# Rescheduling of the two-level matrix products (output projection and FFN down projection): shared operand tiles, deferred accumulator work, run boundaries, prefetch points and the early FFN count

A Trainium2 kernel in Tile, reviewed for correctness before it was run.

## The reference

~~~python
import jax, jax.numpy as jnp
from jax import lax
import numpy as np
D_MODEL = 2048
BATCH = 1
SEQ = 512
DEPTH = 1
A_HEAD_DIM = 128
A_WIDTH = D_MODEL // 2
A_HEADS = A_WIDTH // A_HEAD_DIM
A_CHUNK = 64
B_HEAD_DIM = 128
B_WIDTH = D_MODEL // 2
B_HEADS = B_WIDTH // B_HEAD_DIM
Q_BLOCK = 128
D_FF = -(-(8 * D_MODEL) // (3 * 256)) * 256
N_IN = 4 * A_WIDTH + 3 * B_WIDTH + B_HEADS + 2 * D_MODEL
RMS_EPS = 1e-6
kernel_name = "hgrn2_fox_gated_parallel_sandwich_block"
def _in_split_points():
    sizes = [A_WIDTH] * 4 + [B_WIDTH] * 3 + [B_HEADS, D_MODEL, D_MODEL]
    return [int(v) for v in np.cumsum(sizes)[:-1]]
def rms_norm(x, w):
    xf = x.astype(jnp.float32)
    y = xf * lax.rsqrt(jnp.mean(xf * xf, axis=-1, keepdims=True) + RMS_EPS)
    return (y * w.astype(jnp.float32)).astype(x.dtype)
def hgrn2_mixer(q, f_logit, i, g, lb, norm_w):
    B, S, _ = q.shape
    H, D, C = A_HEADS, A_HEAD_DIM, A_CHUNK
    z = f_logit.astype(jnp.float32)
    lb = lb.astype(jnp.float32)
    log_f = jnp.log(lb + (1.0 - lb) * jax.nn.sigmoid(z))
    k = (1.0 - lb) * jax.nn.sigmoid(-z)
    def to_chunks(t):
        return t.astype(jnp.float32).reshape(B, S // C, C, H, D).transpose(1, 0, 3, 2, 4)
    causal = jnp.tril(jnp.ones((C, C), dtype=bool))[None, None, :, :, None]
    def step(state, inp):
        qc, kc, vc, gc = inp
        b = jnp.cumsum(gc, axis=2)
        o_inter = jnp.einsum('bhtk,bhkv->bhtv', qc * jnp.exp(b), state)
        diff = jnp.where(causal, b[:, :, :, None, :] - b[:, :, None, :, :], -jnp.inf)
        scores = jnp.einsum('bhtsk,bhsk->bhts', qc[:, :, :, None, :] * jnp.exp(diff), kc)
        o_intra = jnp.einsum('bhts,bhsv->bhtv', scores, vc)
        b_last = b[:, :, -1:, :]
        k_dec = kc * jnp.exp(b_last - b)
        new_state = jnp.exp(b_last[:, :, 0, :])[..., None] * state + jnp.einsum('bhsk,bhsv->bhkv', k_dec, vc)
        return new_state, o_inter + o_intra
    state0 = jnp.zeros((B, H, D, D), jnp.float32)
    _, o = lax.scan(step, state0, (to_chunks(q), to_chunks(k), to_chunks(i), to_chunks(log_f)))
    o = o.transpose(1, 0, 3, 2, 4).reshape(B, S, H, D)
    o = rms_norm(o, norm_w) * jax.nn.silu(g.astype(jnp.float32).reshape(B, S, H, D))
    return o.reshape(B, S, A_WIDTH).astype(q.dtype)
def fox_mixer(q, k, v, f_logit):
    B, S, _ = q.shape
    H, D, Qb = B_HEADS, B_HEAD_DIM, Q_BLOCK
    n_blk = S // Qb
    qh = q.reshape(B, S, H, D).transpose(0, 2, 1, 3) * (D ** -0.5)
    kh = k.reshape(B, S, H, D).transpose(0, 2, 1, 3)
    vh = v.reshape(B, S, H, D).transpose(0, 2, 1, 3)
    cum = jnp.cumsum(jax.nn.log_sigmoid(f_logit.astype(jnp.float32)), axis=1).transpose(0, 2, 1)
    q_blocks = qh.reshape(B, H, n_blk, Qb, D).transpose(2, 0, 1, 3, 4)
    c_blocks = cum.reshape(B, H, n_blk, Qb).transpose(2, 0, 1, 3)
    pos_k = jnp.arange(S)
    def block(args):
        idx, q_blk, c_blk = args
        pos_q = idx * Qb + jnp.arange(Qb)
        s = jnp.einsum('bhqd,bhkd->bhqk', q_blk, kh).astype(jnp.float32)
        s = s + c_blk[..., None] - cum[:, :, None, :]
        s = jnp.where((pos_q[:, None] >= pos_k[None, :])[None, None], s, -jnp.inf)
        p = jax.nn.softmax(s, axis=-1)
        return jnp.einsum('bhqk,bhkd->bhqd', p.astype(vh.dtype), vh)
    out = lax.map(block, (jnp.arange(n_blk), q_blocks, c_blocks))
    return out.transpose(1, 0, 3, 2, 4).reshape(B, S, B_WIDTH)
def setup_inputs(seed: int = 0) -> dict:
    key = jax.random.key(seed)
    ks = jax.random.split(key, 14)
    f32 = jnp.float32
    def dense(k, fan_in, fan_out):
        return jax.random.normal(k, (DEPTH, fan_in, fan_out), f32) * fan_in ** -0.5
    def gain(k, n):
        return 1.0 + 0.02 * jax.random.normal(k, (DEPTH, n), f32)
    return {
        "x": jax.random.normal(ks[0], (BATCH, SEQ, D_MODEL), f32),
        "w_in": dense(ks[1], D_MODEL, N_IN),
        "b_fox_f": 0.1 * jax.random.normal(ks[2], (DEPTH, B_HEADS), f32),
        "hgrn_lb_logits": jax.random.normal(ks[3], (DEPTH + 1, A_WIDTH), f32),
        "hgrn_norm_w": gain(ks[4], A_HEAD_DIM),
        "w_up_a": dense(ks[5], A_WIDTH, D_MODEL),
        "w_up_b": dense(ks[6], B_WIDTH, D_MODEL),
        "w_o": dense(ks[7], D_MODEL, D_MODEL),
        "norm_mix_pre": gain(ks[8], D_MODEL),
        "norm_mix_post": gain(ks[9], D_MODEL),
        "norm_ffn_pre": gain(ks[10], D_MODEL),
        "norm_ffn_post": gain(ks[11], D_MODEL),
        "w_ffn_in": dense(ks[12], D_MODEL, 2 * D_FF),
        "w_ffn_down": dense(ks[13], D_FF, D_MODEL),
    }
def reference(x, w_in, b_fox_f, hgrn_lb_logits, hgrn_norm_w, w_up_a, w_up_b, w_o,
              norm_mix_pre, norm_mix_post, norm_ffn_pre, norm_ffn_post, w_ffn_in, w_ffn_down):
    split_points = _in_split_points()
    lb_table = jnp.cumsum(jax.nn.softmax(hgrn_lb_logits.astype(jnp.float32), axis=0), axis=0)
    for l in range(DEPTH):
        h = rms_norm(x, norm_mix_pre[l])
        proj = h @ w_in[l]
        a_q, a_f, a_i, a_g, b_q, b_k, b_v, b_f, g_a, g_b = jnp.split(proj, split_points, axis=-1)
        y_a = hgrn2_mixer(a_q, a_f, a_i, a_g, lb_table[l], hgrn_norm_w[l]) @ w_up_a[l]
        y_b = fox_mixer(b_q, b_k, b_v, b_f + b_fox_f[l]) @ w_up_b[l]
        merged = jax.nn.sigmoid(g_a) * y_a + jax.nn.sigmoid(g_b) * y_b
        x = x + rms_norm(merged @ w_o[l], norm_mix_post[l])
        h = rms_norm(x, norm_ffn_pre[l])
        gate, up = jnp.split(h @ w_ffn_in[l], 2, axis=-1)
        x = x + rms_norm((jax.nn.silu(gate) * up) @ w_ffn_down[l], norm_ffn_post[l])
    return x
_drawn_inputs = setup_inputs
def setup_inputs(seed=0):
    import zlib
    import numpy as np
    out = dict(_drawn_inputs(seed))
    spreads = {}
    factors = {'b_fox_f': 3.012,
     'hgrn_norm_w': 5.039,
     'norm_mix_post': 3.387,
     'norm_ffn_pre': 3.452,
     'norm_ffn_post': 5.033}
    for name, (base, spread) in spreads.items():
        noise = np.random.default_rng([zlib.crc32(name.encode()), seed]).standard_normal(out[name].shape)
        drawn = base * np.exp(spread * noise) if base else spread * noise
        out[name] = __import__('jax').numpy.asarray(drawn.astype(out[name].dtype))
    for name, factor in factors.items():
        out[name] = (out[name] * factor).astype(out[name].dtype)
    return out
~~~

## The kernel before

This version passed the check below.

Parts that the change does not touch are left out, as marked.

~~~python
from contextlib import ExitStack
import concourse.bass as bass
import concourse.tile as tile
from concourse import mybir
from concourse.masks import make_identity
from concourse._compat import with_exitstack
F32 = mybir.dt.float32
F32R = mybir.dt.float32r
U32 = mybir.dt.uint32
AF = mybir.ActivationFunctionType
ALU = mybir.AluOpType
AX = mybir.AxisListType
P = 128
D = 2048
S = 512
KD = D // P
AW = 1024
BW = 1024
H = 8
DFF = 5632
KF = DFF // P
NT = S // P
EPS = 1e-6
LEVELS = (64, 32, 16, 8, 4, 2, 1)
NBIG = 37
NHEAD = 6
NRAWX = 3
NJ0 = 6
NX = 16
NRAW = 3
NHALF = 10
AHEAD = 3
LOAD_AHEAD = 9
XAHEAD = 2
GATE_AHEAD = 5
TAIL = 2
LOAD_ITEMS = 3
SPLIT_ITEMS = 2
@with_exitstack
def block_kernel(ctx: ExitStack, tc: tile.TileContext, x, w_in, b_fox_f, hgrn_lb_logits, hgrn_norm_w,
                 w_up_a, w_up_b, w_o, norm_mix_pre, norm_mix_post, norm_ffn_pre, norm_ffn_post,
                 w_ffn_in, w_ffn_down, out):
    nc = tc.nc
    x = x[0]
    out = out[0]
    w_in, w_up_a, w_up_b, w_o = w_in[0], w_up_a[0], w_up_b[0], w_o[0]
    w_ffn_in, w_ffn_down = w_ffn_in[0], w_ffn_down[0]
    const = ctx.enter_context(tc.tile_pool(name="const", bufs=1))
    wp = ctx.enter_context(tc.tile_pool(name="wp", bufs=NRAW))
    bigp = ctx.enter_context(tc.tile_pool(name="bigp", bufs=NBIG))
    smallp = ctx.enter_context(tc.tile_pool(name="smallp", bufs=4))
    dramp = ctx.enter_context(tc.tile_pool(name="dramp", bufs=1, space=bass.MemoryType.DRAM))
    def big(name, dtype=F32, shape=(P, S)):
        return bigp.tile(list(shape), dtype, tag="big", name=name, bufs=NBIG)
    def wide(name, dtype=F32, shape=(P, 1024)):
        return bigp.tile(list(shape), dtype, tag="wide", name=name, bufs=NX)
    top = {}
    top["ctx"] = ExitStack()
    headp = top["ctx"].enter_context(tc.tile_pool(name="headp", bufs=1))
    psum = {}
    def banks_split(n_acc, n_mix):
# ... lines 62 to 65 left out
        for key, bufs in (("acc", n_acc), ("mix", n_mix)):
            if bufs:
                psum[key] = psum["ctx"].enter_context(
                    tc.tile_pool(name=f"{key}{n}", bufs=bufs, space=bass.MemoryType.PSUM))
    def bank(name, shape=(P, S), kind="mix"):
        return psum[kind].tile(list(shape), F32, tag="ps", name=name)
    banks_split(6, 2)
    seq = []
    def cols(w, c0, kt):
        for k0 in range(0, kt, 8):
            seq.append([((0, 1024), 8, w[k0 * P : (k0 + 8) * P, c0 : c0 + P])])
    for k in range(KD):
        r = w_in[k * P : (k + 1) * P, :]
        seq.append([((0, 256), 1, r[:, 0:256]), ((256, 512), 1, r[:, AW : AW + 256]),
                    ((512, 640), 1, r[:, 2 * AW : 2 * AW + P]), ((640, 768), 1, r[:, 3 * AW : 3 * AW + P])])
    cols(w_in, 2 * AW + P, KD)
# ... lines 82 to 100 left out
    def wpart(name):
        return wp.tile([P, 1024], F32R, tag="wpart", name=name, bufs=NHALF)
    def make_w(i):
        if i in made or i >= len(seq):
            return
        raw = wp.tile([P, 1024], F32, tag="wraw", name=f"wr{i}")
# ... lines 107 to 120 left out
    def next_w():
# ... lines 122 to 125 left out
        return made.pop(i)
    def mm3(ps, wh, wl, xh, xl, first, last):
        nc.tensor.matmul(ps, lhsT=wh, rhs=xl, start=first, stop=False)
        nc.tensor.matmul(ps, lhsT=wh, rhs=xh, start=False, stop=False)
        nc.tensor.matmul(ps, lhsT=wl, rhs=xh, start=False, stop=last)
    def mm3t(ps, wh, wl, xh, xl, first, last):
        nc.tensor.matmul(ps, lhsT=xl, rhs=wh, start=first, stop=False)
        nc.tensor.matmul(ps, lhsT=xh, rhs=wl, start=False, stop=False)
        nc.tensor.matmul(ps, lhsT=xh, rhs=wh, start=False, stop=last)
    def proj(name, xs, n_k, kind="acc"):
        ps = bank(name, kind=kind)
        for k0 in range(0, n_k, 8):
# ... lines 138 to 148 left out
    ident = const.tile([P, P], F32, name="ident")
    make_identity(nc, ident)
    onesm = const.tile([P, P], F32, name="onesm")
    nc.vector.memset(onesm, 1.0)
    mhalf = const.tile([P, 4], F32, name="mhalf")
    nc.vector.memset(mhalf, -0.5)
    warm = const.tile([P, 4], F32, name="warm")
    nc.scalar.activation(warm, mhalf, AF.Copy)
    def rsqrt_mean(dst, ssq, n):
        w = ssq.shape[-1]
        v = smallp.tile([P, 4], F32, name="rs_v")
# ... lines 160 to 165 left out
    def feature_vectors(name, rows):
# ... lines 167 to 174 left out
        vec = const.tile([P, n], F32, name=name)
# ... lines 176 to 181 left out
    ssq = const.tile([P, NT, KD], F32, name="ssq")
# ... lines 183 to 213 left out
    s4 = smallp.tile([P, NT], F32, name="s4")
    nc.vector.tensor_reduce(s4, ssq, AX.X, ALU.add)
    r4 = smallp.tile([P, NT], F32, name="r4")
    rsqrt_mean(r4, s4, D)
    def token_row(r, name):
# ... lines 219 to 223 left out
        row = headp.tile([P, S], F32, name=name)
# ... lines 225 to 232 left out
    bfox = const.tile([H, 1], F32, name="bfox")
    with nc.allow_non_contiguous_dma(reason="eight values"):
        nc.sync.dma_start(bfox, b_fox_f.rearrange("o h -> h o"))
    lmx = smallp.tile([P, H], F32, name="lmx")
    nc.vector.tensor_tensor(lmx, lg[:, 0, :], lg[:, 1, :], ALU.max)
    le = smallp.tile([P, 2, H], F32, name="le")
# ... lines 239 to 241 left out
    lsum = smallp.tile([P, H], F32, name="lsum")
    nc.vector.tensor_tensor(lsum, le[:, 0, :], le[:, 1, :], ALU.add)
    nc.vector.reciprocal(lsum, lsum)
    lb = const.tile([P, H], F32, name="lb")
    nc.vector.tensor_tensor(lb, le[:, 0, :], lsum, ALU.mult)
    oml = const.tile([P, H], F32, name="oml")
    nc.vector.tensor_scalar(oml, lb, -1.0, 1.0, ALU.mult, ALU.add)
    nc.vector.tensor_scalar_max(lb, lb, 2.0 ** -63)
    chunk0 = headp.tile([P, 256], F32, name="chunk0")
    nc.vector.memset(chunk0, 1.0)
    nc.vector.memset(chunk0.rearrange("p (c t) -> p c t", t=P)[:, :, 0:1], 0.0)
    lmask = [headp.tile([P, 4, 2, 64], F32, name="lmask0"), headp.tile([P, 3, 2, 64], F32, name="lmask1")]
# ... lines 254 to 266 left out
    def paired(a, w):
        return a[:, w * 256 : (w + 1) * 256].rearrange("p (j t) -> p j t", t=P)
    def by_parity(fn, out, *ins):
        fn(paired(out, 0), *[even(a) for a in ins])
        fn(paired(out, 1), *[odd_reversed(a) for a in ins])
# ... lines 272 to 300 left out
    def hgrn_head(h, r):
# ... lines 302 to 365 left out
        for c, i in enumerate((0, 2, 1, 3)):
# ... lines 367 to 370 left out
            if c < NT - 1:
                pu = bank(f"{n}pu{c}", (P, P))
                nc.tensor.matmul(pu, lhsT=kdt[:, cs], rhs=it[:, cs], start=True, stop=True)
                new = smallp.tile([P, P], F32, tag="st", name=f"{n}st{c}", bufs=4)
# ... lines 375 to 382 left out
        ss = smallp.tile([P, NT], F32, name="ss")
        nc.vector.tensor_reduce(ss, sq.rearrange("p (c t) -> p c t", t=P), AX.X, ALU.add)
        rs = smallp.tile([P, NT], F32, name="ars")
# ... lines 386 to 415 left out
    for h in range(2, H):
# ... lines 417 to 419 left out
        running.append(hgrn_head(h, parts[h]))
    def merge(o, tag, add_to, took=None, hook=None):
        gates, res = [], []
        for nn in range(KD + GATE_AHEAD):
# ... lines 424 to 452 left out
    cum = headp.tile([H, S], F32, name="cum")
    nc.vector.memset(fa, 1.0)
    nc.vector.tensor_tensor_scan(cum, fa, fb, 0.0, op0=ALU.mult, op1=ALU.add)
    cumd = dramp.tile([H, S], F32, name="cumd")
# ... lines 457 to 464 left out
    def fox_head(h, r):
# ... lines 466 to 477 left out
        def scores(qb):
# ... lines 479 to 487 left out
            nm = smallp.tile([P, 1], F32, name="nm")
            nc.vector.tensor_reduce(nm, s[:, 0:w], AX.X, ALU.max, negate=True)
            sm = smallp.tile([P, 1], F32, name="sm")
            nc.scalar.activation(s[:, 0:w], s[:, 0:w], AF.Exp, bias=nm, accum_out=sm)
            nc.vector.reciprocal(sm, sm)
            nc.vector.tensor_scalar_mul(s[:, 0:w], s[:, 0:w], sm)
        def turn(qb):
            w = (qb + 1) * P
            ppt = bank(f"{n}pt{qb}")
# ... lines 497 to 514 left out
        values(1)
        turn(2)
        scores(3)
        yield
        values(2)
        turn(3)
        yield
        values(3)
        ob.append(split(po, n + "o"))
        yield
    ob = []
    for h in range(H):
        r = {}
        for part in range(3):
            fox_in(h, part, proj(f"b{part}{h}", xs, KD), r)
            if h == 0 and part == 0:
# ... lines 531 to 533 left out
                cumt = const.tile([P, NT, H], F32, name="cumt")
                nc.vector.tensor_copy(cumt, pct)
            step()
        running.append(fox_head(h, r))
    F, L = slice(0, 512), slice(512, 1024)
    def token_parts(dst, i, x1, x2, order):
        f, s = slice(0, 256), slice(256, 512)
        made = [n for n in order if n[0] == "s"]
        at = {"x11": (x1, 0), "x12": (x2, 0), "x22": (x2, 256)}
        sa, sb = big(f"sa{i}"), big(f"sb{i}")
        for q, n in enumerate(made):
            at[n] = ((sa, sb)[q // 2], q % 2 * 256)
        v = {n: t[:, c : c + 256] for n, (t, c) in at.items()}
        nc.vector.tensor_tensor(v["s1"], x1[:, s], x2[:, s], ALU.add)
        nc.vector.tensor_tensor(v["s3"], x1[:, f], x1[:, s], ALU.subtract)
        nc.vector.tensor_tensor(v["s2"], v["s1"], x1[:, f], ALU.subtract)
        nc.vector.tensor_tensor(v["s4"], x2[:, f], v["s2"], ALU.subtract)
        q = 0
        while q < 7:
            t, c = at[order[q]]
            n = 2 if q < 6 and at[order[q + 1]] == (t, c + 256) else 1
            nc.sync.dma_start(dst[i * P : (i + 1) * P, q * 256 : (q + n) * 256], t[:, c : c + n * 256])
            q += n
    PRODUCTS = {"K1": ("p7", "p3"), "K2": ("p1", "p6"), "K3": ("p5", "p2"), "K4": ("p4",),
                "W1": ("p7", "p6"), "W2": ("p1", "p5"), "W3": ("p4",), "D0": ("p2", "p3"), "D1": ("p2", "p3")}
    X_OF = {"p1": "x11", "p2": "x12", "p3": "s4", "p4": "x22", "p5": "s1", "p6": "s2", "p7": "s3"}
    DOWN_ORDER = ("s3", "s4", "x11", "s2", "s1", "x12", "x22")
    WO_ORDER = ("s3", "s2", "x11", "s1", "x22", "x12", "s4")
    class Rows:
        def __init__(self, name, w, parts, order, items, done, place_t):
            self.name, self.w, self.parts, self.order, self.items, self.done = name, w, parts, order, items, done
            self.place_t = place_t
            self.n_loaded = self.n_split = 0
            self.raw, self.ready, self.t, self.acc = {}, {}, {}, {}
        def new_t(self, i):
            place = self.place_t(i)
            if place == "wide":
                self.t[i] = [(wide(f"{self.name}t{i}"), slice(0, 1024))]
            elif place == "big":
                self.t[i] = [(big(f"{self.name}t{i}_{h}"), slice(h * 512, h * 512 + 512)) for h in range(2)]
            else:
                self.t[i] = dramp.tile([P, 1024], F32, name=f"{self.name}t{i}")
        def load_to(self, n):
            while self.n_loaded < min(n, len(self.items)):
                self.load(self.n_loaded)
                self.n_loaded += 1
        def load(self, n):
            kind, i = self.items[n]
            nm = f"{self.name}{n}"
            k1, k2 = [self.w[k * P : (k + 1) * P, :] for k in (2 * i, 2 * i + 1)]
            w = {"a": k1[:, 0:1024], "b": k1[:, 1024:2048], "c": k2[:, 0:1024], "d": k2[:, 1024:2048]}
            got = {}
            def load_w(which, pool=None):
                if pool is None:
                    r = got[which] = wp.tile([P, 1024], F32, tag="wraw", name=nm + which)
                else:
                    r = got[which] = top["rawx"].tile([P, 1024], F32, tag="wrawx", name=nm + which)
                nc.sync.dma_start(r, w[which])
            if kind in ("K1", "W1"):
                self.new_t(i)
            t = self.t.get(i)
            if kind in ("K1", "W1"):
                if isinstance(t, list):
                    for r, cs in t:
                        nc.sync.dma_start(r, w["b"][:, cs])
                else:
                    got["t"] = top["rawx"].tile([P, 1024], F32, tag="wrawx", name=nm + "t")
                    nc.sync.dma_start(got["t"], w["b"])
                if kind == "K1":
                    load_w("d")
                else:
                    load_w("d", "x")
                    load_w("a")
            elif t is not None and not isinstance(t, list):
                got["t"] = top["rawx"].tile([P, 1024], F32, tag="wrawx", name=nm + "t")
                nc.sync.dma_start(got["t"], t)
            if kind == "K2":
                load_w("a")
            elif kind == "K3":
                load_w("d", "x")
                load_w("c")
            elif kind == "W2":
                load_w("d", "x")
                load_w("a")
            elif kind == "W3" or kind == "K4" and self.late_c(i):
                load_w("c")
            elif kind[0] == "D":
                r = got["cd"] = wp.tile([P, 1024], F32, tag="wraw", name=nm + "cd")
                q = int(kind[1])
                for h in range(2):
                    nc.sync.dma_start(r[:, h * 512 : h * 512 + 512],
                                      k2[:, h * 1024 + q * 512 : h * 1024 + q * 512 + 512])
            names = [X_OF[p] for p in PRODUCTS[kind]]
            c0 = self.order.index(names[0]) * 256
            width = 256 * len(names)
            got["x"] = wide(nm + "x", F32R)
            loads.append(nc.sync.dma_start(got["x"][:, width : 2 * width].bitcast(F32),
                                           self.parts[i * P : (i + 1) * P, c0 : c0 + width]))
            self.raw[n] = got
        def late_c(self, i):
            return i % 2 == 1
        def split_to(self, n):
            while self.n_split < min(n, len(self.items)):
                self.load_to(self.n_split + 1)
                self.split(self.n_split)
                self.n_split += 1
        def split(self, n):
            kind, i = self.items[n]
            nm = f"{self.name}{n}"
            got = self.raw.pop(n)
            tt = nc.vector.tensor_tensor
            def parts_of(src, tag):
                hi, lo = wpart(f"{nm}{tag}h"), wpart(f"{nm}{tag}l")
                for a, cs in src:
                    nc.scalar.activation(hi[:, cs], a, AF.Copy)
                def make_lo():
                    for a, cs in src:
                        tt(lo[:, cs], a, hi[:, cs].bitcast(F32), ALU.subtract)
                return hi, lo, make_lo
            def one(which):
                return [(got[which], slice(0, 1024))]
            def add_t(op, a, reverse=False, to=None):
                for u, cs in t:
                    o = u if to is None else to[:, cs]
                    tt(o, *((a[:, cs], u) if reverse else (u, a[:, cs])), op)
            t = one("t") if "t" in got else self.t.get(i)
            names = PRODUCTS[kind]
            width = 256 * len(names)
            xh, xl = got["x"][:, 0:width], got["x"][:, width : 2 * width]
            nc.scalar.activation(xh, xl.bitcast(F32), AF.Copy)
            w = {}
            if kind == "K1":
                w["p3"] = parts_of(one("d"), "d")
                add_t(ALU.subtract, got["d"], reverse=True)
                w["p7"] = parts_of(t, "t")
            elif kind == "K2":
                w["p1"] = parts_of(one("a"), "a")
                add_t(ALU.add, got["a"])
                w["p6"] = parts_of(t, "t")
            elif kind == "K3":
                w["p2"] = parts_of(one("c"), "c")
                add_t(ALU.subtract, got["d"], reverse=True, to=got["d"])
                w["p5"] = parts_of(one("d"), "d")
                if not self.late_c(i):
                    add_t(ALU.subtract, got["c"])
            elif kind in ("K4", "W3"):
                if "c" in got:
                    add_t(ALU.subtract, got["c"])
                w["p4"] = parts_of(t, "t")
            elif kind == "W1":
                add_t(ALU.subtract, got["d"], reverse=True, to=got["d"])
                w["p7"] = parts_of(one("d"), "d")
                for u, cs in t:
                    tt(u, got["a"][:, cs], got["d"][:, cs], ALU.add)
                w["p6"] = parts_of(t, "t")
            elif kind == "W2":
                w["p1"] = parts_of(one("a"), "a")
                add_t(ALU.subtract, got["d"], reverse=True, to=got["d"])
                w["p5"] = parts_of(one("d"), "d")
            else:
                w["cd"] = parts_of(one("cd"), "c")
            tt(xl, xl.bitcast(F32), xh.bitcast(F32), ALU.subtract)
            for v in w.values():
                v[2]()
            if "t" in got and kind in ("K1", "K2") or "t" in got and kind == "K3" and not self.late_c(i):
                nc.sync.dma_start(self.t[i], got["t"])
            if kind[0] == "D":
                q = int(kind[1])
                h, l, _ = w["cd"]
                wq = {("p2", q): (h[:, F], l[:, F]), ("p3", q): (h[:, L], l[:, L])}
            else:
                wq = {(p, q): (w[p][0][:, (F, L)[q]], w[p][1][:, (F, L)[q]]) for p in names for q in range(2)}
            self.ready[n] = (wq, {p: (xh[:, j * 256 : (j + 1) * 256], xl[:, j * 256 : (j + 1) * 256])
                                  for j, p in enumerate(names)})
        def run(self, kind, tail, rows_first=False, hook=None, after=None):
            ns = [n for n, it in enumerate(self.items) if it[0] == kind]
            n0, n1 = ns[0], ns[-1] + 1
            qs = (int(kind[1]),) if kind[0] == "D" else (0, 1)
            names = sorted(PRODUCTS[kind], key=self.turn.index)
            blocks = [(p, q, t) for p in names for q in qs for t in range(2)]
            banks = {b: bank(f"{self.name}{kind}{b[0]}{b[1]}{b[2]}") for b in blocks}
            def block(b, n):
                p, q, t = b
                w, x = self.ready[n]
                ts_ = slice(t * P, (t + 1) * P)
                mm3t(banks[b], *w[p, q], x[p][0][:, ts_], x[p][1][:, ts_], n == n0, n == n1 - 1)
            for n in range(n0, n1 - tail):
                self.load_to(n + LOAD_ITEMS)
                self.split_to(n + SPLIT_ITEMS)
                for b in blocks:
                    block(b, n)
                if hook is not None:
                    hook(n - n0)
                del self.ready[n]
            self.split_to(n1)
            if rows_first:
                blocks.sort(key=lambda b: b[2])
            for at, b in enumerate(blocks):
                for n in range(n1 - tail, n1):
                    block(b, n)
                self.take(*b, banks[b])
                if at == 1:
                    self.load_to(n1 + 2)
                    self.split_to(n1 + 1)
                    if after is not None:
                        after()
            for n in range(n1 - tail, n1):
                del self.ready[n]
        turn = ("p7", "p3", "p1", "p6", "p2", "p5", "p4")
        def take(self, p, q, t, ps):
            a, nm = self.acc, f"{self.name}{q}{t}"
            add = lambda o, u, v: nc.vector.tensor_tensor(o, u, v, ALU.add)
            key = lambda c: (c, q, t)
            def copy(c):
                a[key(c)] = big(nm + c)
                nc.scalar.activation(a[key(c)], ps, AF.Copy)
            def finish(c, half, n):
                self.done(half, t, 2 * n + q, a.pop(key(c)))
            wo_way = "W1" in [it[0] for it in self.items]
            if p == "p7":
                copy("c21")
            elif p == "p1":
                copy("c11")
                if wo_way:
                    add(a[key("c12")], ps, a[key("c12")])
                    add(a[key("c21")], a[key("c12")], a[key("c21")])
            elif p == "p6":
                if wo_way:
                    copy("c12")
                else:
                    u = big(nm + "u")
                    add(u, ps, a[key("c11")])
                    add(a[key("c12")], a[key("c12")], u)
                    add(a[key("c21")], a[key("c21")], u)
            elif p == "p5":
                a[key("c22")] = big(nm + "c22")
                add(a[key("c22")], ps, a[key("c21")])
                finish("c22", 1, 1)
                add(a[key("c12")], ps, a[key("c12")])
                if not wo_way:
                    finish("c12", 0, 1)
            elif p == "p4":
                nc.vector.tensor_tensor(a[key("c21")], a[key("c21")], ps, ALU.subtract)
                finish("c21", 1, 0)
            elif p == "p2":
                add(a[key("c11")], ps, a[key("c11")])
                finish("c11", 0, 0)
            elif wo_way:
                add(a[key("c12")], ps, a[key("c12")])
                finish("c12", 0, 1)
            else:
                copy("c12")
    def row_vector(name, src):
        tiles = []
        for c in range(4):
            r = big(f"{name}{c}")
            nc.sync.dma_start(r, src[0:1, c * S : (c + 1) * S].to_broadcast([P, S]))
            tiles.append(r)
        return tiles
    n_pairs = KD // 2
    md = dramp.tile([n_pairs * P, 1792], F32, name="md")
    wo = Rows("wo", w_o, md, WO_ORDER, [(kind, i) for kind in ("W1", "W2", "W3", "D0", "D1") for i in range(n_pairs)],
              lambda *a: wo_done(*a), lambda i: "wide")
    def last_hook(nn):
        if nn == KD + 1:
            top["ctx"].close()
            top["ctx"] = ExitStack()
            top["rawx"] = top["ctx"].enter_context(tc.tile_pool(name="rawx", bufs=NRAWX, reuse_waits="tile"))
        if nn == KD + GATE_AHEAD - 1:
            wo.load_to(2)
            wo.split_to(1)
    merge(ob, "b", ma, lambda i, x1, x2: token_parts(md, i, x1, x2, WO_ORDER), last_hook)
    with tc.issue_after(loads[-1].ins):
        wpost = row_vector("wpost", norm_mix_post)
    banks_split(8, 0)
    psum["mix"] = psum["acc"]
    x1d = dramp.tile([S, D], F32, name="x1d")
    mo, xr, diag = {}, {}, {}
    so_ = const.tile([P, NT, 4], F32, name="so")
    s2_ = const.tile([P, NT, 4], F32, name="s2")
    def load_rows(t):
        with tc.issue_after(loads[-1].ins):
            for c in range(4):
                xr[t, c] = big(f"xr{t}_{c}")
                nc.sync.dma_start(xr[t, c], x[t * P : (t + 1) * P, c * S : (c + 1) * S])
    def wo_done(half, t, c, ps):
        t = 2 * half + t
        mo[t, c] = big(f"mo{t}_{c}")
        nc.vector.tensor_tensor(mo[t, c], ps, wpost[c], ALU.mult)
        nc.scalar.activation(ps, ps, AF.Square, accum_out=so_[:, t, c : c + 1])
        if any((t, c_) not in mo for c_ in range(4)):
            return
        s = smallp.tile([P, 1], F32, name="wos")
        nc.vector.tensor_reduce(s, so_[:, t, :], AX.X, ALU.add)
        r = smallp.tile([P, 1], F32, name="wor")
        rsqrt_mean(r, s, D)
        for c_ in range(4):
            x1 = xr[t, c_]
            nc.vector.scalar_tensor_tensor(x1, mo[t, c_], r, x1, ALU.mult, ALU.add)
            nc.sync.dma_start(x1d[t * P : (t + 1) * P, c_ * S : (c_ + 1) * S], x1)
            nc.scalar.activation(mo[t, c_], x1, AF.Square, accum_out=s2_[:, t, c_ : c_ + 1])
        s = smallp.tile([P, 1], F32, name="wos")
        nc.vector.tensor_reduce(s, s2_[:, t, :], AX.X, ALU.add)
        r = smallp.tile([P, 1], F32, name="wor")
        rsqrt_mean(r, s, D)
        diag[t] = smallp.tile([P, P], F32, tag="st", name=f"diag{t}", bufs=4)
        nc.vector.tensor_scalar_mul(diag[t], ident, r)
    KH = KD // 2
    hraw = []
    hx = [dict() for _ in range(KH)]
    def parts_of(src, i, names, kind):
        w = src.shape[-1]
        if kind == "wide" or w < S:
            both = (wide if kind == "wide" else big)(f"h{names[0]}{i}", F32R)
            hi, lo = both[:, 0:w], both[:, w : 2 * w]
        else:
            hi, lo = big(f"h{names[0]}{i}h", F32R), big(f"h{names[0]}{i}l", F32R)
        nc.scalar.activation(hi, src, AF.Copy)
        nc.vector.tensor_tensor(lo, src, hi.bitcast(F32), ALU.subtract)
        for n, name in enumerate(names):
            hx[i][name] = (hi[:, n * 256 : (n + 1) * 256], lo[:, n * 256 : (n + 1) * 256])
    def take_h(th, i):
        pt = bank(f"hp{th}_{i}", (P, 2, 2, P))
        for kk in range(2):
# ... lines 858 to 882 left out
    actd = dramp.tile([KF // 2 * P, 1792], F32, name="actd")
    WITH = {"p1": "h11", "p2": "h12", "p3": "s4", "p4": "h22", "p5": "s1", "p6": "s2", "p7": "s3"}
    ALL = ("p1", "p3", "p7", "p5", "p6", "p2", "p4")
    EARLY, REST = ("p1", "p2"), ("p3", "p7", "p5", "p6", "p4")
# ... lines 887 to 892 left out
    def raw_w(key, name, j, which):
        if key + (which,) in raws:
            return raws[key + (which,)]
        pool, tag = (wp, "wraw") if which in ("a" if key[1] else "ac") else (top["rawx"], "wrawx")
        r = raws[key + (which,)] = pool.tile([P, 1024], F32, tag=tag, name=f"{name}{which}{j}")
        kh, c0 = ("abcd".index(which)) // 2, ("abcd".index(which)) % 2 * DFF + j * P
        loads.append(nc.sync.dma_start(
            r.rearrange("p (k n) -> p k n", k=KH),
            w_ffn_in[kh * 1024 : (kh + 1) * 1024, c0 : c0 + P].rearrange("(k p) n -> p k n", p=P)))
        return r
    ORDER = {"p1": "a", "p2": "c", "p3": "d", "p7": "b", "p5": "a", "p6": "", "p4": "c"}
    ahead = {"w": 0, "l": 0}
    def key_of(i):
        return (work[i][0], work[i][2] is EARLY)
    def load_to(i):
        while ahead["l"] < min(i, len(work)):
            n = ahead["l"]
            for which in ORDER[work[n][1]]:
# ... lines 911 to 913 left out
    def parts_to(i):
        while ahead["w"] < min(i, len(work)):
            n = ahead["w"]
            ahead["w"] += 1
            j, p, _ = work[n]
            key = key_of(n)
            load_to(n + 1)
            a, b, c, d = (raws.get(key + (x,)) for x in "abcd")
            if p == "p7":
                nc.vector.tensor_tensor(d, d, b, ALU.subtract)
            elif p == "p5":
                nc.vector.tensor_tensor(b, b, a, ALU.subtract)
            elif p == "p6":
                nc.vector.tensor_tensor(a, a, d, ALU.add)
            elif p == "p4":
                nc.vector.tensor_tensor(c, a, c, ALU.subtract)
            src = {"p1": a, "p2": c, "p3": d, "p7": d, "p5": b, "p6": a, "p4": c}[p]
            wh = wpart(f"fh{n}")
            wl = wpart(f"fl{n}")
            nc.scalar.activation(wh, src, AF.Copy)
            nc.vector.tensor_tensor(wl, src, wh.bitcast(F32), ALU.subtract)
            wparts[n] = (wh, wl)
    def rows_hook(at):
        if at in (1, 3):
            load_rows(2 + at // 2)
    def rows_hook0(at):
        if at in (2, 4):
            load_rows(at // 2 - 1)
    def take_first(at):
        take_h(0, at)
    def ffn_ahead():
        load_to(4)
        parts_to(2)
    wo.run("W1", TAIL)
    wo.run("W2", TAIL, hook=rows_hook)
    wo.run("W3", TAIL, rows_first=True)
    wo.run("D0", TAIL, hook=rows_hook0)
    wo.run("D1", TAIL, rows_first=True, hook=take_first, after=ffn_ahead)
    for i in range(n_pairs - TAIL, KH):
        take_h(0, i)
    first_half, second_half = slice(0, 256), slice(256, 512)
    sst = const.tile([P, NT, 4], F32, name="sst")
    mw, x1r, wfp = {}, {}, []
    nk = KF // 2
    def down_hook(at):
        with tc.issue_after(loads[-1].ins):
            for half in range(2 if at == 4 else 0):
                r = wide(f"wfp{half}")
                nc.sync.dma_start(r, norm_ffn_post[0:1, half * 1024 : (half + 1) * 1024].to_broadcast([P, 1024]))
                wfp.extend((r[:, 0:S], r[:, S : 2 * S]))
    def x1_hook(at):
        if at % 4 == 1 and len(x1r) < 16:
            t = len(x1r) // 4
            with tc.issue_after(loads[-1].ins):
                for half in range(2):
                    r = wide(f"x1r{t}_{half}")
                    nc.sync.dma_start(r, x1d[t_row(t) * P : (t_row(t) + 1) * P, half * 1024 : (half + 1) * 1024])
                    x1r[t_row(t), 2 * half], x1r[t_row(t), 2 * half + 1] = r[:, 0:S], r[:, S : 2 * S]
            if t == 1:
                finish_rows(2)
                finish_rows(3)
    def t_row(t):
        return (t + 2) % 4
    rinv = {}
    def finish_rows(t):
        for c in range(4):
            nc.vector.scalar_tensor_tensor(mw[t, c], mw[t, c], rinv[t], x1r[t, c], ALU.mult, ALU.add)
            nc.sync.dma_start(out[t * P : (t + 1) * P, c * S : (c + 1) * S], mw[t, c])
    def down_done(half, t, c, ps):
        t = 2 - 2 * half + t
        mw[t, c] = big(f"mw{t}_{c}")
        nc.vector.tensor_tensor(mw[t, c], ps, wfp[c], ALU.mult)
        nc.scalar.activation(ps, ps, AF.Square, accum_out=sst[:, t, c : c + 1])
        if any((t, c_) not in mw for c_ in range(4)):
            return
        s = smallp.tile([P, 1], F32, name="fs")
        nc.vector.tensor_reduce(s, sst[:, t, :], AX.X, ALU.add)
        rinv[t] = const.tile([P, 1], F32, name=f"fr{t}")
        rsqrt_mean(rinv[t], s, D)
        if half == 1:
            finish_rows(t)
    dn = Rows("dn", w_ffn_down, actd, DOWN_ORDER, [(kind, i) for kind in ("K1", "K2", "K3", "K4") for i in range(nk)],
              down_done, lambda i: "dram" if i % 4 == 2 else "big" if i % 5 in (1, 3) else "wide")
    gt, ut, tt, prod, open_bank, acts = {}, {}, {}, {}, {}, {}
    for n, (j, p, place) in enumerate(work):
        load_to(n + LOAD_AHEAD)
        parts_to(n + AHEAD)
        for i in range(2 * (n - 4), 2 * (n - 3)):
            if 0 <= i < KH:
                take_h(1, i)
        wh, wl = wparts.pop(n)
        at = place.index(p)
        if at % 2 == 0:
            open_bank[j] = bank(f"f{j}{p}")
        ps = prod[j, p] = open_bank[j][:, at % 2 * 256 : (at % 2 + 1) * 256]
        for i in range(KH):
            cs = slice(i * P, (i + 1) * P)
            xh, xl = hx[i][WITH[p]]
            mm3(ps, wh[:, cs], wl[:, cs], xh, xl, i == 0, i == KH - 1)
        first = place is EARLY
        if p == ("p2" if first else "p3" if place is ALL else ""):
            gt[j] = big(f"g{j}")
            nc.scalar.activation(gt[j][:, second_half], prod[j, "p1"], AF.Copy)
        if first:
            if p == "p2":
                nc.vector.tensor_tensor(gt[j][:, first_half], prod[j, "p2"], gt[j][:, second_half], ALU.add)
            continue
        if p == ("p3" if place is ALL else "p7"):
            ut[j] = big(f"u{j}")
            nc.scalar.activation(ut[j][:, first_half], prod[j, "p3"], AF.Copy)
        if p == ("p5" if place is ALL else "p6"):
            nc.vector.tensor_tensor(ut[j][:, first_half], prod[j, "p5"], ut[j][:, first_half], ALU.add)
        if p == ("p2" if place is ALL else "p6"):
            t_ = tt[j] = big(f"t{j}")
            g1 = gt[j][:, second_half]
            nc.vector.tensor_tensor(t_[:, first_half], prod[j, "p6"], g1, ALU.add)
            if place is ALL:
                nc.vector.tensor_tensor(gt[j][:, first_half], prod[j, "p2"], g1, ALU.add)
            nc.vector.tensor_tensor(t_[:, second_half], prod[j, "p7"], t_[:, first_half], ALU.add)
            nc.vector.tensor_tensor(ut[j][:, second_half], prod[j, "p5"], t_[:, second_half], ALU.add)
            nc.vector.tensor_tensor(ut[j][:, first_half], ut[j][:, first_half], t_[:, first_half], ALU.add)
        if p == "p4":
            g, u, t_ = gt.pop(j), ut.pop(j), tt.pop(j)
            nc.vector.tensor_tensor(g[:, second_half], t_[:, second_half], prod[j, "p4"], ALU.subtract)
            nc.scalar.activation(t_, g, AF.Sigmoid)
            nc.vector.tensor_tensor(g, g, t_, ALU.mult)
            nc.vector.tensor_tensor(g, g, u, ALU.mult)
            acts[j] = g
            if j % 2 == 1:
                token_parts(actd, j // 2, acts.pop(j - 1), acts.pop(j), DOWN_ORDER)
        if n == len(work) - 3:
            dn.load_to(2)
            dn.split_to(1)
    dn.run("K1", TAIL)
    dn.run("K2", TAIL)
    dn.run("K3", TAIL, hook=down_hook)
    dn.run("K4", 4, rows_first=True, hook=x1_hook)
    top["ctx"].close()
    psum["ctx"].close()
_INS = ["x", "w_in", "b_fox_f", "hgrn_lb_logits", "hgrn_norm_w", "w_up_a", "w_up_b", "w_o", "norm_mix_pre",
        "norm_mix_post", "norm_ffn_pre", "norm_ffn_post", "w_ffn_in", "w_ffn_down"]
_OUTS = [((1, 512, 2048), "float32")]
def kernel(**inputs):
    import numpy as _np
    import concourse.bacc as _bacc
# ... lines 1059 to 1063 left out
    for name in _INS:
        a = _np.ascontiguousarray(inputs[name])
        arrays[f"in_{name}_dram"] = a
        args.append(nc.dram_tensor(f"in_{name}_dram", a.shape, _mybir.dt.from_np(a.dtype), kind="ExternalInput").ap())
    for i, (shape, dtype) in enumerate(_OUTS):
        dt = _mybir.dt.from_np(_np.dtype(dtype))
        args.append(nc.dram_tensor(f"out_{i}_dram", shape, dt, kind="ExternalOutput").ap())
    with _tile.TileContext(nc) as tc:
        block_kernel(tc, *args)
    r = _run(nc, [arrays], core_ids=[0])
    got = tuple(r.results[0][f"out_{i}_dram"] for i in range(len(_OUTS)))
    return got[0]
~~~

## The change

The change shortens the gaps between consecutive product runs in `Rows`. The next run's first items are loaded and split before the last item's matmuls. Vector work that does not free a PSUM bank is queued in `self.later` and issued in the second trip of the following run. `D1` reuses the split activations that `D0` loaded, all `take_h(0, i)` calls now fall inside `D1`'s trips, the `x1r` residual loads are spread more evenly over the trips, and one more FFN column block runs its early products (`NJ0 = 7`).

~~~diff
--- before.py
+++ after.py
@@ -24,17 +24,16 @@
 LEVELS = (64, 32, 16, 8, 4, 2, 1)
 NBIG = 37
 NHEAD = 6
 NRAWX = 3
-NJ0 = 6
+NJ0 = 7
 NX = 16
 NRAW = 3
 NHALF = 10
 AHEAD = 3
 LOAD_AHEAD = 9
 XAHEAD = 2
 GATE_AHEAD = 5
-TAIL = 2
 LOAD_ITEMS = 3
 SPLIT_ITEMS = 2
 @with_exitstack
 def block_kernel(ctx: ExitStack, tc: tile.TileContext, x, w_in, b_fox_f, hgrn_lb_logits, hgrn_norm_w,
@@ -563,9 +562,9 @@
         def __init__(self, name, w, parts, order, items, done, place_t):
             self.name, self.w, self.parts, self.order, self.items, self.done = name, w, parts, order, items, done
             self.place_t = place_t
             self.n_loaded = self.n_split = 0
-            self.raw, self.ready, self.t, self.acc = {}, {}, {}, {}
+            self.raw, self.ready, self.t, self.acc, self.x_kept, self.later = {}, {}, {}, {}, {}, []
         def new_t(self, i):
             place = self.place_t(i)
             if place == "wide":
                 self.t[i] = [(wide(f"{self.name}t{i}"), slice(0, 1024))]
@@ -624,13 +623,18 @@
                     nc.sync.dma_start(r[:, h * 512 : h * 512 + 512],
                                       k2[:, h * 1024 + q * 512 : h * 1024 + q * 512 + 512])
             names = [X_OF[p] for p in PRODUCTS[kind]]
             c0 = self.order.index(names[0]) * 256
+            self.raw[n] = got
+            if kind == "D1":
+                got["x"] = self.x_kept.pop(i)
+                return
             width = 256 * len(names)
             got["x"] = wide(nm + "x", F32R)
+            if kind == "D0":
+                self.x_kept[i] = got["x"]
             loads.append(nc.sync.dma_start(got["x"][:, width : 2 * width].bitcast(F32),
                                            self.parts[i * P : (i + 1) * P, c0 : c0 + width]))
-            self.raw[n] = got
         def late_c(self, i):
             return i % 2 == 1
         def split_to(self, n):
             while self.n_split < min(n, len(self.items)):
@@ -659,9 +663,10 @@
             t = one("t") if "t" in got else self.t.get(i)
             names = PRODUCTS[kind]
             width = 256 * len(names)
             xh, xl = got["x"][:, 0:width], got["x"][:, width : 2 * width]
-            nc.scalar.activation(xh, xl.bitcast(F32), AF.Copy)
+            if kind != "D1":
+                nc.scalar.activation(xh, xl.bitcast(F32), AF.Copy)
             w = {}
             if kind == "K1":
                 w["p3"] = parts_of(one("d"), "d")
                 add_t(ALU.subtract, got["d"], reverse=True)
@@ -691,9 +696,10 @@
                 add_t(ALU.subtract, got["d"], reverse=True, to=got["d"])
                 w["p5"] = parts_of(one("d"), "d")
             else:
                 w["cd"] = parts_of(one("cd"), "c")
-            tt(xl, xl.bitcast(F32), xh.bitcast(F32), ALU.subtract)
+            if kind != "D1":
+                tt(xl, xl.bitcast(F32), xh.bitcast(F32), ALU.subtract)
             for v in w.values():
                 v[2]()
             if "t" in got and kind in ("K1", "K2") or "t" in got and kind == "K3" and not self.late_c(i):
                 nc.sync.dma_start(self.t[i], got["t"])
@@ -716,63 +722,78 @@
                 p, q, t = b
                 w, x = self.ready[n]
                 ts_ = slice(t * P, (t + 1) * P)
                 mm3t(banks[b], *w[p, q], x[p][0][:, ts_], x[p][1][:, ts_], n == n0, n == n1 - 1)
-            for n in range(n0, n1 - tail):
+            for n in range(n0, n1):
                 self.load_to(n + LOAD_ITEMS)
                 self.split_to(n + SPLIT_ITEMS)
+                while n > n0 and self.later:
+                    self.later.pop(0)()
+                if n == n1 - tail:
+                    break
                 for b in blocks:
                     block(b, n)
                 if hook is not None:
                     hook(n - n0)
-                del self.ready[n]
             self.split_to(n1)
             if rows_first:
                 blocks.sort(key=lambda b: b[2])
             for at, b in enumerate(blocks):
                 for n in range(n1 - tail, n1):
                     block(b, n)
-                self.take(*b, banks[b])
-                if at == 1:
-                    self.load_to(n1 + 2)
-                    self.split_to(n1 + 1)
-                    if after is not None:
-                        after()
-            for n in range(n1 - tail, n1):
+                self.take(*b, banks[b], rows_first)
+                if at == 1 and after is not None:
+                    after()
+            for n in range(n0, n1):
                 del self.ready[n]
-        turn = ("p7", "p3", "p1", "p6", "p2", "p5", "p4")
-        def take(self, p, q, t, ps):
+        turn = ("p3", "p7", "p1", "p6", "p2", "p5", "p4")
+        def take(self, p, q, t, ps, at_once):
             a, nm = self.acc, f"{self.name}{q}{t}"
             add = lambda o, u, v: nc.vector.tensor_tensor(o, u, v, ALU.add)
             key = lambda c: (c, q, t)
+            wo_way = "W1" in [it[0] for it in self.items]
             def copy(c):
                 a[key(c)] = big(nm + c)
                 nc.scalar.activation(a[key(c)], ps, AF.Copy)
+            def later(fn):
+                if at_once:
+                    fn()
+                else:
+                    self.later.append(fn)
             def finish(c, half, n):
-                self.done(half, t, 2 * n + q, a.pop(key(c)))
-            wo_way = "W1" in [it[0] for it in self.items]
+                later(lambda: self.done(half, t, 2 * n + q, a.pop(key(c))))
             if p == "p7":
                 copy("c21")
             elif p == "p1":
                 copy("c11")
                 if wo_way:
                     add(a[key("c12")], ps, a[key("c12")])
-                    add(a[key("c21")], a[key("c12")], a[key("c21")])
             elif p == "p6":
                 if wo_way:
                     copy("c12")
-                else:
-                    u = big(nm + "u")
-                    add(u, ps, a[key("c11")])
+                    return
+                u = big(nm + "u")
+                add(u, ps, a[key("c11")])
+                def add_u():
                     add(a[key("c12")], a[key("c12")], u)
                     add(a[key("c21")], a[key("c21")], u)
+                later(add_u)
+            elif p == "p5" and wo_way:
+                u, u5 = a[key("c12")], big(nm + "u5")
+                add(u5, ps, u)
+                a[key("c12")] = u5
+                def add_u5():
+                    a[key("c22")] = big(nm + "c22")
+                    add(a[key("c22")], u5, a[key("c21")])
+                    add(a[key("c21")], u, a[key("c21")])
+                later(add_u5)
+                finish("c22", 1, 1)
             elif p == "p5":
                 a[key("c22")] = big(nm + "c22")
                 add(a[key("c22")], ps, a[key("c21")])
+                add(a[key("c12")], ps, a[key("c12")])
                 finish("c22", 1, 1)
-                add(a[key("c12")], ps, a[key("c12")])
-                if not wo_way:
-                    finish("c12", 0, 1)
+                finish("c12", 0, 1)
             elif p == "p4":
                 nc.vector.tensor_tensor(a[key("c21")], a[key("c21")], ps, ALU.subtract)
                 finish("c21", 1, 0)
             elif p == "p2":
@@ -798,10 +819,11 @@
         if nn == KD + 1:
             top["ctx"].close()
             top["ctx"] = ExitStack()
             top["rawx"] = top["ctx"].enter_context(tc.tile_pool(name="rawx", bufs=NRAWX, reuse_waits="tile"))
+        if nn == KD + 2:
+            wo.load_to(1)
         if nn == KD + GATE_AHEAD - 1:
-            wo.load_to(2)
             wo.split_to(1)
     merge(ob, "b", ma, lambda i, x1, x2: token_parts(md, i, x1, x2, WO_ORDER), last_hook)
     with tc.issue_after(loads[-1].ins):
         wpost = row_vector("wpost", norm_mix_post)
@@ -939,19 +961,19 @@
     def rows_hook0(at):
         if at in (2, 4):
             load_rows(at // 2 - 1)
     def take_first(at):
-        take_h(0, at)
+        for i in range(2 * at - 2, 2 * at):
+            if 0 <= i < KH:
+                take_h(0, i)
     def ffn_ahead():
         load_to(4)
         parts_to(2)
-    wo.run("W1", TAIL)
-    wo.run("W2", TAIL, hook=rows_hook)
-    wo.run("W3", TAIL, rows_first=True)
-    wo.run("D0", TAIL, hook=rows_hook0)
-    wo.run("D1", TAIL, rows_first=True, hook=take_first, after=ffn_ahead)
-    for i in range(n_pairs - TAIL, KH):
-        take_h(0, i)
+    wo.run("W1", 1)
+    wo.run("W2", 1, hook=rows_hook)
+    wo.run("W3", 2, rows_first=True)
+    wo.run("D0", 1, hook=rows_hook0)
+    wo.run("D1", 2, rows_first=True, hook=take_first, after=ffn_ahead)
     first_half, second_half = slice(0, 256), slice(256, 512)
     sst = const.tile([P, NT, 4], F32, name="sst")
     mw, x1r, wfp = {}, {}, []
     nk = KF // 2
@@ -961,18 +983,16 @@
                 r = wide(f"wfp{half}")
                 nc.sync.dma_start(r, norm_ffn_post[0:1, half * 1024 : (half + 1) * 1024].to_broadcast([P, 1024]))
                 wfp.extend((r[:, 0:S], r[:, S : 2 * S]))
     def x1_hook(at):
-        if at % 4 == 1 and len(x1r) < 16:
-            t = len(x1r) // 4
+        if 1 <= at < 9:
+            t, half = t_row((at - 1) // 2), (at - 1) % 2
             with tc.issue_after(loads[-1].ins):
-                for half in range(2):
-                    r = wide(f"x1r{t}_{half}")
-                    nc.sync.dma_start(r, x1d[t_row(t) * P : (t_row(t) + 1) * P, half * 1024 : (half + 1) * 1024])
-                    x1r[t_row(t), 2 * half], x1r[t_row(t), 2 * half + 1] = r[:, 0:S], r[:, S : 2 * S]
-            if t == 1:
-                finish_rows(2)
-                finish_rows(3)
+                r = wide(f"x1r{t}_{half}")
+                nc.sync.dma_start(r, x1d[t * P : (t + 1) * P, half * 1024 : (half + 1) * 1024])
+                x1r[t, 2 * half], x1r[t, 2 * half + 1] = r[:, 0:S], r[:, S : 2 * S]
+        if at in (10, 12):
+            finish_rows(2 + (at - 10) // 2)
     def t_row(t):
         return (t + 2) % 4
     rinv = {}
     def finish_rows(t):
@@ -1043,11 +1063,11 @@
                 token_parts(actd, j // 2, acts.pop(j - 1), acts.pop(j), DOWN_ORDER)
         if n == len(work) - 3:
             dn.load_to(2)
             dn.split_to(1)
-    dn.run("K1", TAIL)
-    dn.run("K2", TAIL)
-    dn.run("K3", TAIL, hook=down_hook)
+    dn.run("K1", 1)
+    dn.run("K2", 1)
+    dn.run("K3", 1, hook=down_hook)
     dn.run("K4", 4, rows_first=True, hook=x1_hook)
     top["ctx"].close()
     psum["ctx"].close()
 _INS = ["x", "w_in", "b_fox_f", "hgrn_lb_logits", "hgrn_norm_w", "w_up_a", "w_up_b", "w_o", "norm_mix_pre",
~~~

## The check

The check is the build for the chip, then a run in the instruction-level simulator with its race detector on. The run must end, and the outputs must be finite and agree with the reference within bounds. The ways it can end:

A. it passes
B. a data race: two accesses to the same memory (SBUF, PSUM or DRAM) that nothing orders, a PSUM bank conflict among them
C. a semaphore race: a wait that different increments can meet, or an increment or clear that is not ordered with a wait and can change what the wait sees
D. deadlock or hang: instructions wait on each other for ever, whether the build finds the cycle, the simulator stops, or the run times out
E. NaN or inf turns up in an output or on the way
F. wrong values: finite, but they differ from the reference by more than the check allows
G. a read of memory that was never written or still holds another tile's data, or an access out of bounds
H. the build refuses the kernel: no space, an operand or instruction that the hardware rules do not allow, or a check of the builder such as low-precision accumulation
I. the chip stops the program with an error

## The review, before the run

**Shared x between D0 and D1.** `self.x_kept[i] = got["x"]` is set when D0 item i (index 24+i) loads. It is popped when D1 item i (32+i) loads, always later in the list. Both kinds use `("p2", "p3")`, hence the same `c0` and width. D0's split writes hi by ScalarE and turns xl into lo in place. Both are skipped under `kind != "D1"`, so the subtraction happens once. D1's matmuls read the same tile, so Tile keeps it alive and ordered.

**`wide` slots, 16.**
- W1 to W3 hold 8 t tiles and leave 8 for x. Each t is freed by its W3 split.
- D0 then holds 8 x tiles, each until the matmuls of its D1 item. The visible `parts_of` suggests one wide tile per `take_h(0, i)`, which gives at most 8 + 8 = 16. If the left-out lines take more, kept x tiles are still freed by D1 matmuls, which do not need them.
- In K4 the residual loads are denser, one per trip at 1..8. By trip 8 there are 8 `x1r`, 2 `wfp` and the t tiles still unsplit. By then x for items 0..10 is already placed. Those matmuls can run, and ten `wpart` slots at two per item let splits reach item 15. Rows 2 and 3 of `x1r` are freed by `finish_rows`, which needs no later wide tile. No cycle.

**`big` slots, 37.**
- W2 into W3: wpost 4, c21 4, u 4, u5 4, c11 4, xr 8 make 28. Even four c22 and four mo with nothing freed make 36.
- D1: wpost 4, accumulators 8, xr 16 make 28. `hraw` adds up to 8 while rows 2 and 3 of xr drain.
- Down: t 14, c12, c21, c11 and the deferred u make 30.
- FFN: about 24 for the h parts, by capacity, plus 7 gt, u and t make 33. The first `token_parts` needs 24 + 7 + 2 = 33 once u and t are free.

**Deferred work.** `while n > n0 and self.later` drains in the second trip of the next run.
- W2's `add_u5` precedes W3's p4, which needs c21.
- K2's `add_u` precedes K3's p5.
- D0's finishes precede D1's takes.
- K3's finishes precede `finish_rows(2)` at trip 10, and `wfp` exists from K3 trip 4.
- W3, D1 and K4 pass `rows_first=True`, so `at_once` leaves nothing queued.
- No deferred function reads `ps`; banks are freed by the immediate copy or add. Closures bind per call.

**Algebra.** In the `wo` path u = P1+P6 and u5 = P5+u. Then c22 = u5+P7, c21 = u+P7 and c12 = u5, later plus P3. These are the old sums. With the new `turn`, K1 runs p3 before p7, both plain copies. `u = P6 + c11` is formed in K2, before K3 adds P2 to c11.

**Run boundaries.** Every run breaks at `n == n1 - tail` after loading and splitting. With tail 1 it has split item n1, at four `wpart` tiles per item. Two items hold 8 of 10, and the rest wait only on earlier matmuls. K4 with tail 4 needs 8. `del self.ready` now comes at the end, but slots follow accessors: `xr` and `mo` are never dropped from their dicts either.

**PSUM.** W1, W2, K1, K2 and K3 use 8 banks. D1 uses 4 plus those of `take_h`. `start` and `stop` still follow n0 and n1-1, so each bank's group opens with a clearing matmul, as the Trainium skill's PSUM page requires. VectorE adds take one PSUM input.

**Hooks.** `take_first` covers 0..7 at trips 1..4, and D1's loop reaches trip 5. It needs rows 2 and 3, finished in W3. `x1_hook` fills rows 2, 3, 0, 1 before any use; K4's loop runs trips 0..17.

**Earlier W1 load.** At `KD + 2`, `rawx` is open (since `KD + 1`), the gate products that read xs should all be issued, and pair 0 of `md` should be written many trips before. The one `wraw` tile held until the split leaves two for others.

**NJ0 odd.** Block 6's activation waits in `acts` for block 7, which is in the ALL list.

Least trust: slot pressure in `wide` during D1 and K4, because the body of `take_h` is not shown.

A 87%, B 2%, C 1%, D 4%, E 1%, F 2%, G 1%, H 2%, I 0%.
Forecast: A

## The result

The version passed the check. It also gave the right result on a Trainium2 chip.

## Which parts matter

Each of these was run through the same check:

- the change without its part at lines 628 to 695 (from `width = 256 * len(names)`) of the kernel before: passed the check

## Why

The version passed, and the same change without its part at lines 628 to 695 also passed. That part is the sharing of x tiles between D0 and D1. Nothing else in the change depends on it for correctness: D1 is right with its own load and split, and with the kept tile.

**Kept x tiles.** D0 and D1 both map to `("p2", "p3")`, so they ask for the same columns and width. D0's split runs `nc.scalar.activation(xh, xl.bitcast(F32), AF.Copy)` and then turns xl into the low part in place. The guards `if kind != "D1":` keep this to one time. Without the second guard, xl would become low minus high, and finite wrong values would follow. The line `self.raw[n] = got` also had to move above the early `return`; left at the end, `self.raw.pop(n)` would find no entry for D1 while the kernel was being built. Neither slip was run.

**Deferred vector work.** `self.later` is drained by `while n > n0 and self.later:`, in the second trip of the next run. All takes of a run come after its loop, so the drain precedes every take of the next run.
- W2's `add_u5` comes before W3's p4 subtracts from c21, and the queue holds it ahead of the c22 finish that needs its result.
- K2's `add_u` comes before K3's p5 reads c21 and c12. Its sum `add(u, ps, a[key("c11")])` is taken at once, while c11 still holds only P1.
- W3, D1 and K4 pass `rows_first=True`, which becomes `at_once`, so their finishes are not queued. D1 and K4 are the last runs of their `Rows` objects, so no later run would drain what they queued.

No queued function reads the bank `ps` of `take`; the `ps` parameter of `wo_done` and `down_done` receives an SBUF accumulator. Had one read the bank, a bank would have stayed occupied into the next run.

**The new sums.** In the `wo` path u is P6 + P1 and u5 is P5 + u. Then c22 is u5 + P7, c21 is u + P7, and c12 becomes u5. These are the old sums; for c22 the order of addition changes. `a[key("c12")] = u5` rebinds the entry, while the deferred closure keeps the old `u`. If u had been overwritten in place, c21 would have gained P5.

**Run boundaries.** The loop breaks at `n == n1 - tail` only after loading and splitting. With tail 1, that trip has split item n1, the first of the next run. Two items with at most four `wpart` tiles each use at most 8 of the 10 slots.

**Residual rows.** `x1_hook` loads one half row at each trip 1 to 8, through `t_row`: rows 2, 3, 0, 1. `finish_rows` runs at trips 10 and 12, and K4 has 22 items and tail 4, so its loop covers trips 0 to 17. The `rinv` values for rows 2 and 3 come from K3's finishes, drained at K4's trip 1. Rows 0 and 1 finish at K4's takes, after all their loads.

**Hidden activations.** `take_first` covers indices 0 to 7 at trips 1 to 4; D1 has 8 items and tail 2, so its loop reaches trip 5.

**Not settled.** The result shows that the slots suffice, but not how near 16 `wide` or 37 `big` come to running out; the body of `take_h` is left out. No run separates the deferral, the tails, the hooks or `NJ0 = 7` from the rest. Whether the kernel became faster is not shown.

## On a chip

This version also gave the right result on a Trainium2 chip, so for the inputs of that run its correctness was also seen on hardware. In general, the Trainium skill's PSUM page says that the chip raises no error when one accumulation group clears another's written-bits, so only a comparison of results catches it. Nothing shown measures the time that the change was meant to save.

## The review in hindsight

The forecast was right. The deciding step was the walk over `self.later`: it paired each queued addition with the first take that needs its result, and saw that `rows_first` leaves nothing queued after K4. The check of D0 and D1 held as well, and the run without that part agrees that the sharing is optional.

The slot counts were weaker than their form suggests. "16" for `wide` in D1 and "33" for `big` in the FFN rest on guesses about `take_h` and the work list, whose lines are left out; the review said so for `wide` and named it as the place of least trust. The review also called the `wo` sums "the old sums" without adding that the order of addition in c22 changes, which is harmless here. It did not mention that `self.raw[n] = got` had to move above the early return.

## What to carry to other kernels

When a change postpones vector work into a later run, list for each postponed step its inputs, the first reader of its output and the trip at which it is drained, and make sure that the last run on each queue leaves nothing queued. When two passes share a tile that is transformed in place, check that every transforming line is guarded and that the bookkeeping still happens on the early-return path. Check that nothing postponed still reads a PSUM bank, and that a value which a postponed step still reads is not overwritten before it.
